# A change to a kernel

A Trainium2 kernel in raw Bass. Each change is traced through the code before it is run; then its result is given, and at the end why.

## The inputs

From the reference program:

~~~python
D_MODEL = 1024
BATCH = 1
SEQ = 2048
DEPTH = 1
DEC_BATCH = 8
DEC_SEQ = 4
PAST_LEN = 8192
PAGE_SIZE = 128
HEAD_DIM = 64
D_SB = D_MODEL // 2
H_SB = D_SB // HEAD_DIM
CH_MLP = 128
D_MLP = D_MODEL - D_SB
G_MLP = D_MLP // CH_MLP
D_MIX = D_SB + D_MLP
D_IN = 3 * D_SB + 2 * D_MLP
CHUNK = 128
Q_BLOCK = 128
D_FF = 2816
CONV_W = 3
N_MOD = 6
SB_BIAS_INIT = -8.0
EPS = 1e-6
kernel_name = 'hymba_style_stickbreak_gmlp_convffn_step'
_drawn_inputs = setup_inputs
def setup_inputs(seed: int = 0) -> dict:
    key = jax.random.key(seed)
    ks = jax.random.split(key, 24)
    n_pages = PAST_LEN // PAGE_SIZE
    n_used = DEC_BATCH * n_pages
    n_pool = n_used + (n_used + 3) // 4
    nrm = jax.random.normal
    f32 = jnp.float32
    return {
        'x_prompt': nrm(ks[0], (BATCH, SEQ, D_MODEL), f32),
        'x_sample': nrm(ks[1], (DEC_BATCH, DEC_SEQ, D_MODEL), f32),
        'c_prompt': nrm(ks[2], (BATCH, D_MODEL), f32),
        'c_sample': nrm(ks[3], (DEC_BATCH, D_MODEL), f32),
        'cache_k': nrm(ks[4], (DEPTH, n_pool, PAGE_SIZE, H_SB, HEAD_DIM), f32),
        'cache_v': nrm(ks[5], (DEPTH, n_pool, PAGE_SIZE, H_SB, HEAD_DIM), f32),
        'state_conv': nrm(ks[6], (DEPTH, DEC_BATCH, CONV_W - 1, 2 * D_FF), f32),
        'page_table': jax.random.permutation(ks[7], n_pool)[:n_used].reshape(DEC_BATCH, n_pages).astype(jnp.int32),
        'norm1_g': 1.0 + 0.02 * nrm(ks[8], (DEPTH, D_MODEL), f32),
        'norm2_g': 1.0 + 0.02 * nrm(ks[9], (DEPTH, D_MODEL), f32),
        'w_ada': 0.5 * D_MODEL ** -0.5 * nrm(ks[10], (DEPTH, D_MODEL, N_MOD * D_MODEL), f32),
        'b_ada': 0.02 * nrm(ks[11], (DEPTH, N_MOD * D_MODEL), f32),
        'w_in': D_MODEL ** -0.5 * nrm(ks[12], (DEPTH, D_MODEL, D_IN), f32),
        'q_norm_g': 1.0 + 0.02 * nrm(ks[13], (DEPTH, HEAD_DIM), f32),
        'k_norm_g': 1.0 + 0.02 * nrm(ks[14], (DEPTH, HEAD_DIM), f32),
        'sb_bias': SB_BIAS_INIT + 0.5 * nrm(ks[23], (DEPTH, H_SB), f32),
        'v_norm_g': 1.0 + 0.02 * nrm(ks[15], (DEPTH, G_MLP, CH_MLP), f32),
        'w_s': CHUNK ** -0.5 * nrm(ks[16], (DEPTH, G_MLP, CHUNK, CHUNK), f32),
        'b_s': 1.0 + 0.1 * nrm(ks[17], (DEPTH, G_MLP, CHUNK), f32),
        'w_out': D_MIX ** -0.5 * nrm(ks[18], (DEPTH, D_MIX, D_MODEL), f32),
        'w_up': D_MODEL ** -0.5 * nrm(ks[19], (DEPTH, D_MODEL, 2 * D_FF), f32),
        'conv_w': CONV_W ** -0.5 * nrm(ks[20], (DEPTH, CONV_W, 2 * D_FF), f32),
        'conv_b': 0.02 * nrm(ks[21], (DEPTH, 2 * D_FF), f32),
        'w_down': D_FF ** -0.5 * nrm(ks[22], (DEPTH, D_FF, D_MODEL), f32),
    }
def setup_inputs(seed=0):
    import zlib
    import numpy as np
    out = dict(_drawn_inputs(seed))
    spreads = {}
    factors = {'cache_k': 8.0,
     'cache_v': 8.0,
     'norm1_g': 2.974,
     'norm2_g': 8.318,
     'q_norm_g': 8.0,
     'k_norm_g': 7.886,
     'sb_bias': 4.58,
     'v_norm_g': 8.252,
     'b_s': 3.68,
     'conv_b': 8.0}
    for name, (base, spread) in spreads.items():
        noise = np.random.default_rng([zlib.crc32(name.encode()), seed]).standard_normal(out[name].shape)
        drawn = base * np.exp(spread * noise) if base else spread * noise
        out[name] = __import__('jax').numpy.asarray(drawn.astype(out[name].dtype))
    for name, factor in factors.items():
        out[name] = (out[name] * factor).astype(out[name].dtype)
    return out
~~~

## The kernel

This version passes the check below. Parts that the changes do not touch are left out, as marked.

~~~python
import concourse.bass as bass
from concourse import mybir
from contextlib import ExitStack
F32 = mybir.dt.float32
BF16 = mybir.dt.bfloat16
I32 = mybir.dt.int32
ALU = mybir.AluOpType
ACT = mybir.ActivationFunctionType
AX = mybir.AxisListType
P = 128
D = 1024
KT = D // P
SEQ = 2048
NSEQ, TS = 8, 4
S = NSEQ * TS
H, HD = 8, 64
DSB = H * HD
# ... lines 18 to 23 left out
CT = 512
NCH = SEQ // CT
# ... lines 26 to 30 left out
def next_inputs(nc, sem, ctx):
    return {"w": ctx.enter_context(nc.sbuf_tensor("in_w", [P, KT, DIN], F32)),
            "hT": ctx.enter_context(nc.sbuf_tensor("in_hT", [P, 2, KT, 2 * P], F32)),
            "hs": ctx.enter_context(nc.sbuf_tensor("in_hs", [P, KT, S], F32)),
            "w_loaded": {kind: sem("in_w_loaded_" + kind) for kind in IN_COLUMNS},
            "sq": ctx.enter_context(nc.sbuf_tensor("in_sq", [P, 2 * DSB], F32)), "rs": ctx.enter_context(nc.sbuf_tensor("in_rs", [P, 2 * P], F32)),
# ... lines 37 to 45 left out
def prepare(nc, sem, a, k, nxt):
    with ExitStack() as ctx:
# ... lines 48 to 67 left out
        x0, sq, rs = nxt["hT"][:, 0, :, :], nxt["sq"], nxt["rs"]
# ... lines 69 to 106 left out
        def _(act):
# ... lines 108 to 125 left out
            act.activation(rs[:], pS[:, 0:2 * P], ACT.Sqrt, scale=1.0 / D, bias=k["eps"][:]).then_inc(x_rooted, 1)
# ... lines 127 to 174 left out
        def _(dve):
            dve.memset(cT[:], 0.0).then_inc(cT_zero, 1)
            dve.wait_ge(c_silu, 1)
            dve.tensor_tensor(c_rows[:], c_rows[:], c_sig[:], ALU.mult).then_inc(c_silu, 1)
# ... lines 179 to 182 left out
            dve.reciprocal(rs[:], rs[:]).then_inc(x_inverted, 1)
# ... lines 184 to 228 left out
    before, late = None, ([], [], [])
# ... lines 230 to 258 left out
        before = p
    return events + [("turn", before, "k"), ("copy", before, "k")]
def ordinals(events):
    seen, at = {}, {}
    for event in events:
        seen[event[0]] = seen.get(event[0], 0) + 1
        at[event] = seen[event[0]]
# ... lines 266 to 315 left out
    at = GROUP_ORDER.index(p)
    return GROUP_ORDER[at - 1] if at else None
def project_in(nc, sem, a, k, nxt, dr, out):
    with ExitStack() as ctx:
# ... lines 320 to 326 left out
        sq, rs = nxt["sq"], nxt["rs"]
# ... lines 328 to 335 left out
        prod_done, taken, added = sem("in_product_done"), sem("in_product_taken"), sem("in_product_added")
        squared, folded, statted, rooted, inverted = (sem("in_" + n) for n in ("x_squared", "x_folded", "x_summed", "x_rooted", "x_inverted"))
        scaled, h_ready, hs_ready = sem("in_x_scaled"), sem("in_h_ready"), sem("in_h_sample_ready")
        sums_ready, diffs_ready = sem("in_sums_ready"), sem("in_diffs_ready")
# ... lines 340 to 349 left out
        def tiles(p):
# ... lines 351 to 353 left out
        def prod(product):
            return IN_PRODUCTS.index(product) + 1
# ... lines 356 to 387 left out
        def _(sp):
# ... lines 389 to 400 left out
            def store_cols(use, p):
# ... lines 402 to 405 left out
                sp.dma_start(dst, src[:, :, 0:tiles(p) * size(p)]).then_inc(stored[use], 16)
# ... lines 407 to 427 left out
            for event in IN_EVENTS:
                name, *which = event
                if name == "mul" and which[1:] in (["v", 1], ["g", "s"]):
                    p, kind, part = which
                    if part == 1 and p + 2 < NPAIR:
                        sp.wait_ge(prod_done, prod((p, "v", 1)))
# ... lines 434 to 453 left out
        def _(pe):
            def multiply(p, kind, part):
# ... lines 456 to 462 left out
                if part == "s":
# ... lines 464 to 467 left out
                    for n, (half, kt) in enumerate(left + right):
                        first, final = n in (0, KT), n in (KT - 1, KT + len(right) - 1)
# ... lines 470 to 475 left out
                    last.then_inc(prod_done, 1)
# ... lines 477 to 481 left out
                if kind == "u" and part == 6:
                    pe.wait_ge(sums_ready, 4 * p + 4)
                if kind == "v":
# ... lines 485 to 487 left out
                    last.then_inc(prod_done, 1)
                    return
                if p == 0 and part in (6, 7, 4):
                    pe.wait_ge(diffs_ready, 4 * (IN_KINDS.index(kind)) + {6: 3, 7: 3, 4: 4}[part])
# ... lines 492 to 496 left out
                last.then_inc(prod_done, 1)
# ... lines 498 to 504 left out
            for event in IN_EVENTS:
# ... lines 506 to 545 left out
                elif name == "turn":
                    p, use = which
                    R = size(p)
                    if use == "om":
                        pe.wait_ge(om_ready, om_count(p, tiles(p) - 1))
# ... lines 551 to 562 left out
        def _(act):
            def free_raw(p, kind):
# ... lines 565 to 568 left out
                if kind == "u" and p != SAMPLE:
                    before = NPAIR - 2 if earlier == SAMPLE else earlier
                    act.wait_ge(turn_done, TURN_AT[before, "om", tiles(before) - 1])
# ... lines 572 to 584 left out
            def take(p, kind, part):
# ... lines 586 to 589 left out
                act.wait_ge(prod_done, prod(product))
# ... lines 591 to 613 left out
            for event in IN_EVENTS:
# ... lines 615 to 630 left out
                elif name == "root":
# ... lines 632 to 635 left out
                    act.activation(rs[:, 0:n], pS[:, 0:n], ACT.Sqrt, scale=1.0 / D, bias=k["eps"][:]).then_inc(rooted, 1)
                elif name == "modulate":
# ... lines 638 to 640 left out
                    for kt in range(KT):
                        tile = hT[:, p % 2, kt, :]
                        act.activation(tile, tile, ACT.Identity, scale=k["gain"][:, 0, kt, 0:1], bias=k["mod"][:, kt, 0:1]).then_inc(h_ready, 1)
# ... lines 644 to 658 left out
                elif name == "hroot":
# ... lines 660 to 665 left out
                    act.activation(hroot[at, 0:n], hss[at, 0:n], ACT.Sqrt, scale=1.0 / per, bias=k["eps"][at, :]).then_inc(hroot_ready, 1)
                elif name == "copy":
# ... lines 668 to 679 left out
                    for t in range(tiles(p)):
# ... lines 681 to 683 left out
                        if use == "q":
                            act.activation(into, src, ACT.Identity, scale=k["qg"][:, 0:1]).then_inc(copied, 1)
# ... lines 686 to 691 left out
        def _(dve):
            def add(p, kind, part):
                product = (p, kind, part)
                t, half, ahead = {2: (0, 0, 1), 7: (1, 1, 5), 3: (0, 1, 6)}[part]
                dve.wait_ge(prod_done, prod(product))
# ... lines 697 to 699 left out
            for event in IN_EVENTS:
# ... lines 701 to 712 left out
                elif name == "tdiff":
# ... lines 714 to 717 left out
                    for i, (into, one, two) in enumerate(((T3, B22, B12), (B12, B12, B11), (T2, B22, B12), (T4, B21, T2))):
                        if i:
                            dve.wait_ge(diffs_ready, n + i)
                        dve.tensor_tensor(into, one, two, ALU.subtract).then_inc(diffs_ready, 1)
                elif name == "invert":
# ... lines 723 to 725 left out
                    dve.reciprocal(rs[:, 0:n], rs[:, 0:n]).then_inc(inverted, 1)
                    if p == SAMPLE:
                        dve.wait_ge(inverted, IN_AT[event])
                        dve.tensor_tensor(hs[:], hs[:], rs[:, 0:S].unsqueeze(1).to_broadcast([P, KT, S]), ALU.mult).then_inc(hs_ready, 1)
# ... lines 730 to 741 left out
                elif name == "hnorm":
# ... lines 743 to 752 left out
                    dve.tensor_tensor(tile, tile, hrstd[at, 0:n].unsqueeze(2).to_broadcast([R, n, e]), ALU.mult).then_inc(normed, 1)
# ... lines 754 to 769 left out
        def _(pool):
            for event in IN_EVENTS:
# ... lines 772 to 777 left out
                elif name == "scale":
                    p = which[0]
                    pool.wait_ge(inverted, IN_AT["invert", p])
                    for half in range(2):
                        tile = hT[:, p % 2, halfk * half:halfk * half + halfk, :]
                        pool.tensor_tensor(tile, tile, rs[:].unsqueeze(1).to_broadcast([P, halfk, 2 * P]), ALU.mult).then_inc(scaled, 1)
                elif name == "sums":
# ... lines 785 to 788 left out
                    if p:
                        pool.wait_ge(prod_done, prod((p - 1, "k", 3)))
                    pool.tensor_tensor(S1, A21, A22, ALU.add).then_inc(sums_ready, 1)
                    pool.tensor_tensor(S3, A11, A21, ALU.subtract).then_inc(sums_ready, 1)
                    pool.wait_ge(sums_ready, 4 * p + 1)
                    pool.tensor_tensor(S2, S1, A11, ALU.subtract).then_inc(sums_ready, 1)
                    pool.wait_ge(sums_ready, 4 * p + 3)
                    pool.tensor_tensor(S4, A12, S2, ALU.subtract).then_inc(sums_ready, 1)
                elif name == "gain":
# ... lines 798 to 807 left out
                    pool.tensor_tensor(tile, tile, by, ALU.mult).then_inc(gained, 1)
# ... lines 809 to 813 left out
LEFT_ROWS = 4
# ... lines 815 to 824 left out
def attend_prompt(nc, sem, a, k, dr, out, sa):
# ... lines 826 to 830 left out
    def row_end(n):
        place = n // 2 % (LEFT_ROWS // 2)
# ... lines 833 to 835 left out
        at = row_end(n) - (i + 1) * P
# ... lines 837 to 841 left out
    with ExitStack() as ctx:
# ... lines 843 to 940 left out
        def _(act):
# ... lines 942 to 948 left out
            with act.Fori(0, TURNS) as it:
                for s in range(NS + LAG + 1):
                    if s < NS:
# ... lines 952 to 957 left out
                        for into, sign, scale, ready in ((go, 1, -QK_SCALE, go_ready), (stop, 0, QK_SCALE, stop_ready)):
                            for e in range(2):
                                ins = act.activation(into[:, s % RS, e, c:KC], pZ[:, s % 2, e, c:KC], ACT.Sigmoid, scale=scale,
# ... lines 961 to 976 left out
        def _(dve):
# ... lines 978 to 985 left out
            with dve.Fori(0, TURNS) as it:
                dve.wait_ge(stop_ready, NS * it + 2)
                dve.tensor_scalar(bias[:], k["bias"][:, :, bass.ds(2 * PAIRS * it, 2 * PAIRS)], 1.0, None, ALU.mult).then_inc(bias_ready, 1)
                for s in range(NS + LAG):
# ... lines 990 to 994 left out
                    if s < NS:
# ... lines 996 to 1000 left out
                        for e in range(2):
# ... lines 1002 to 1004 left out
                            dve.tensor_tensor_scan(left[:, e, x0:x1][:, ::-1], go[:, r, e, c:KC][:, ::-1], other, first,
                                                   ALU.mult, ALU.bypass).then_inc(left_ready, 1)
        @block.gpsimd
        def _(pool):
            with pool.Fori(0, TURNS) as it:
                for s, (p, n, i, lo, hi) in enumerate(steps):
                    c, (x0, x1) = KC - (hi - lo), span(s)
                    pool.wait_ge(stop_ready, NS * it + s + 3)
                    for e in range(2):
                        pool.wait_ge(left_ready, 2 * (NS * it + s) + e + 1)
                        w = stop[:, s % RS, e, c:KC]
                        pool.tensor_tensor(w, w, left[:, e, x0 + 1:x1 + 1], ALU.mult).then_inc(w_ready, 1)
# ... lines 1017 to 1023 left out
class SampleAttention:
    def __init__(self, nc, sem, sb, a, k, dr, out):
# ... lines 1026 to 1039 left out
        self.go_ready, self.stop_ready, self.carried = sem("s_go_ready"), sem("s_stop_ready"), sem("s_carried")
# ... lines 1041 to 1047 left out
    def sp_inputs(self, sp):
        cols = lambda t: self.dr[t][0:DSB, SEQ:SEQ + S].rearrange("(r p) q -> p r q", p=P)
        sp.dma_start(self.qraw[:], cols("qT")).then_inc(self.in_loaded, 16)
        sp.dma_start(self.knew[:], cols("kT")).then_inc(self.in_loaded, 16)
# ... lines 1052 to 1138 left out
    def act_gates(self, act, c0, z):
        act.activation(self.go[:, c0:ZC], z, ACT.Sigmoid, scale=-QK_SCALE, bias=self.k["bias_s"][:, 1:2]).then_inc(self.go_ready, 1)
        act.activation(self.stop[:, c0:ZC], z, ACT.Sigmoid, scale=QK_SCALE, bias=self.k["bias_s"][:, 0:1]).then_inc(self.stop_ready, 1)
# ... lines 1142 to 1152 left out
    def dve_new(self, dve):
        for g in range(2):
            self.dve_weights(dve, g, g, ZC - TS)
            dve.tensor_copy(self.left[:, g, 0:1], self.left[:, g, ZC - TS:ZC - TS + 1]).then_inc(self.carried, 1)
            dve.wait_ge(self.wT_done, g + 1)
            self.dve_move(dve, slice(0, TS), 1, g)
    def dve_weights(self, dve, Z, g, c0):
# ... lines 1160 to 1162 left out
        dve.tensor_tensor_scan(back(left, c0, ZC), back(self.go, c0, ZC), back(self.go, c0, ZC), left[:, ZC:ZC + 1],
                               ALU.mult, ALU.bypass).then_inc(self.left_ready, 1)
        dve.wait_ge(self.left_ready, Z + 1)
        dve.wait_ge(self.stop_ready, Z + 1)
        dve.tensor_tensor(self.stop[:, c0:ZC], self.stop[:, c0:ZC], left[:, c0 + 1:ZC + 1], ALU.mult).then_inc(self.w_ready, 1)
    def dve_move(self, dve, r, n, g):
        dve.tensor_copy(self.wT[r, 0:n, :].rearrange("p j q -> p (j q)"), self.pZ[g][r, ZC:ZC + n * P]).then_inc(self.wT_read, 1)
    def dve_piece(self, dve, N, i):
        m, g = N // 2, N % 2
        if i == WEIGH:
            dve.tensor_copy(self.left[:, g, ZC:ZC + 1], self.left[:, g, 0:1]).then_inc(self.carried, 1)
            dve.wait_ge(self.carried, N + 3)
# ... lines 1175 to 1193 left out
CW = CT + S
OUT, UP, DOWN = "out", "up", "down"
HALVES = KT // 2
# ... lines 1197 to 1199 left out
def block_order():
    units = [(OUT, p, 0) for p in range(HALVES)]
    after = {f: [(DOWN, f - 10, 0)] for f in range(10, 14)}
    after.update({18: [(DOWN, 0, 1)], 19: [(DOWN, 1, 1)], 21: [(DOWN, 2, 1), (DOWN, 3, 1)] + [(DOWN, p, 2) for p in range(HALVES)]})
    for f in range(FT):
        units += [(UP, f, 0)] + after.get(f, [])
    return units
BLOCKS = block_order()
LAST = BLOCKS[-1]
def unit_order():
    units = []
    for c in range(NCH):
# ... lines 1212 to 1216 left out
    return units + [(NCH - 1,) + LAST]
UNIT = unit_order()
NU = len(UNIT)
AT_UNIT = {unit: n for n, unit in enumerate(UNIT)}
PLAIN = {n: at for at, n in enumerate(n for n, unit in enumerate(UNIT) if unit[0] == NCH - 1 and unit[1] != UP)}
def depth(n):
    _, kind, _, g = UNIT[n]
    return min(KT, FT - KT * g) // 2 if kind == DOWN else HALVES
def is_carried(n):
    return UNIT[n][1:] == LAST and n < NU - 1
def opens_stage(c):
    return AT_UNIT[c, OUT, 0, 0]
def product_order():
# ... lines 1230 to 1236 stand in the diff
                order.append((n - 1, 4))
# ... lines 1238 to 1246 stand in the diff
assert len(PRODUCTS) == len(set(PRODUCTS)) == 7 * NU
PROD_AT = {np: at + 1 for at, np in enumerate(PRODUCTS)}
TAKEN = [(n, p) for n, p in PRODUCTS if UNIT[n][1] == UP and p in (1, 4, 6, 5)]
TAKE_AT = {np: at + 1 for at, np in enumerate(TAKEN)}
ADD_AT = {np: at + 1 for at, np in enumerate(np for np in PRODUCTS if np not in TAKE_AT)}
DIFFS = [(UP, 0), (DOWN, 0), (DOWN, 1), (DOWN, 2), (OUT, 0)]
DIFF_AT = {key: 4 * n for n, key in enumerate(DIFFS)}
# ... lines 1254 to 1257 left out
    return sum(1 for at in range(HALVES * c + q + 1) if x_slot(at // HALVES, at % HALVES) == x_slot(c, q))
def stage_plan(c, steps):
    last = c == NCH - 1
    events = []
    follow = {}
    at = lambda *block: AT_UNIT[(c,) + block]
    for key, places in (((DOWN, 0), (((UP, 9, 0), 5), ((UP, 9, 0), 3), ((UP, 10, 0), 6), ((UP, 10, 0), 7))),
                        ((DOWN, 1), (((UP, 17, 0), 5), ((UP, 17, 0), 3), ((UP, 18, 0), 6), ((UP, 18, 0), 7))),
                        ((DOWN, 2), (((DOWN, 3, 1), 6), ((DOWN, 3, 1), 5), ((DOWN, 3, 1), 7), ((DOWN, 3, 1), 3)))):
        for i, (unit, p) in enumerate(places):
            follow[at(*unit), p] = ("diff", key, i)
    if not last:
        places = ((1, 2), (1, 7), (2, 2), (2, 7)) if c < NCH - 2 else ((2, 2), (2, 6), (2, 7), (2, 3))
        for i, (q, p) in enumerate(places):
            follow[at(DOWN, q, 2), p] = ("diff", (OUT, 0), i)
    final = at(OUT, HALVES - 1, 0)
    carried = AT_UNIT[(c - 1,) + LAST] if c else None
    up = at(UP, 0, 0)
# ... lines 1276 to 1293 stand in the diff
            events.append((follow[n, p], 0.0))
        if p == 4 and UNIT[n][1] == OUT and UNIT[n][2] < HALVES - 1:
            events.append((("square", UNIT[n][2]), 0.0))
        events += [(event, 0.0) for event in marks.get((n, p), ())]
    pieces = [(q, i) for q in steps for i in (SCORE, WEIGH, MOVE, SUM)]
    close = at(DOWN, 2, 1) if NSTEP - 1 in steps else NU
    total = sum(cost for event, cost in events if event[0] != "mul" or event[1] < close)
    plan, spent, placed, since = [], 0.0, 0, 9
    held = False
    for event, cost in events:
        plan.append(event)
        spent += cost
        if event == ("mul", final, 1):
            held = True
        if event == ("mul", up, 1):
# ... lines 1309 to 1326 left out
PLANS = [stage_plan(c, STEPS[c]) for c in range(NCH)]
def finish_layer(nc, sem, a, k, dr, out, sa):
    with ExitStack() as ctx:
        sb = lambda name, shape, dt=F32: ctx.enter_context(nc.sbuf_tensor("ff_" + name, shape, dt))
        w = sb("w", [P, RING, 2 * D])
        act_in = sb("act_in", [P, KT, CW])
        diff = {kind: sb("diff_" + kind, [P, 3, HALVES, CW // 2]) for kind in (UP, DOWN)}
# ... lines 1334 to 1336 left out
        rs = sb("rs", [P, CW])
# ... lines 1338 to 1342 left out
        at = 2 * NSEQ * 2 * FT
# ... lines 1344 to 1348 left out
        prod_done, taken, added = sem("ff_product_done"), sem("ff_product_taken"), sem("ff_product_added")
        squared, summed, rooted, inverted = sem("ff_squared"), sem("ff_summed"), sem("ff_rooted"), sem("ff_inverted")
        scaled_dve, scaled_pool, h_ready, hs_ready = sem("ff_scaled_dve"), sem("ff_scaled_pool"), sem("ff_h_ready"), sem("ff_h_sample_ready")
        sums_ready, diffs_ready = sem("ff_sums_ready"), sem("ff_diffs_ready")
# ... lines 1353 to 1357 left out
        def width(c):
            return CW if c == NCH - 1 else CT
        def taps_width(c):
            return CW + NEAR if c == NCH - 1 else CT
        def x_of(c, d):
            return x[:, x_slot(c, d % HALVES), d // HALVES, :]
        def prod(n, p):
            return PROD_AT[n, p]
        def ups(c, f):
            return FT * c + f
        def diffs_made(c, kind, g, n):
            if kind == OUT:
                c -= 1
            return 4 + 4 * len(DIFFS) * c + DIFF_AT[kind, g] + n
# ... lines 1372 to 1382 left out
        def moving_of(c, kind, g):
            W, H = width(c), width(c) // 2
            n = min(KT, FT - KT * g) // 2 if kind == DOWN else HALVES
            src, first = (hidden, KT * g % HT) if kind == DOWN else (act_in, 0)
            lo, hi = slice(first, first + n), slice(first + n, first + 2 * n)
            T2, T3, T4 = (diff[UP if kind == UP or g == 2 else DOWN][:, q, 0:n, 0:H] for q in range(3))
            return src[:, lo, 0:H], src[:, lo, H:W], src[:, hi, 0:H], src[:, hi, H:W], T2, T3, T4
        def load_w(eng, n):
            if n >= RING:
                eng.wait_ge(prod_done, prod(n - RING, 4))
            m = 4 * depth(n) * P
            eng.dma_start(w[:, n % RING, 0:m], a["w_units"][BLOCKS.index(UNIT[n][1:])][:, 0:m]).then_inc(w_loaded[n % RING], 16)
        def w_landed(eng, n):
            eng.wait_ge(w_loaded[n % RING], 16 * (n // RING + 1))
        def prompt_half(c, half):
# ... lines 1398 to 1404 stand in the diff
            H = width(UNIT[n][0]) // 2
            return pB[2 * (n % 2)][:, 0:H], pB[2 * (n % 2) + 1][:, 0:H]
        def columns(c):
            return slice(CT * c, CT * c + width(c))
        block = ctx.enter_context(nc.Block())
        @block.sync
        def _(sp):
            cat = dr["catT"].rearrange("(r p) q -> p r q", p=P)
            sp.dma_start(act_in[:, :, 0:CT], cat[:, :, 0:CT]).then_inc(in_loaded, 16)
            for c in range(NCH - 1):
# ... lines 1415 to 1419 left out
            sp.dma_start(act_in[:, :, CT:CW], cat[:, :, SEQ:SEQ + S]).then_inc(ins_loaded, 16)
            sp.dma_start(halo_s.rearrange("p f b r -> p (f b r)"), a["state_cols"]).then_inc(st_loaded, 16)
            sp.wait_ge(halo_out, 2 * FT * NCH)
# ... lines 1423 to 1427 left out
        def _(pe):
            def multiply(n, p):
                c, kind, q, g = UNIT[n]
# ... lines 1431 to 1433 left out
                opens = (q == 0)
                if p == 1:
# ... lines 1436 to 1438 left out
                    if opens and kind == OUT:
                        pe.wait_ge(in_loaded, 16 * c + 16)
                    if opens and kind == UP:
                        pe.wait_ge(rooted, 2 * c + 2)
                        pe.wait_ge(h_ready, 2 * KT * c + HALVES)
                    if opens and kind == DOWN:
                        pe.wait_ge(hid_ready, ups(c, KT * g + depth(n)))
                if p == 2:
                    if n >= 2:
                        drained(pe, n - 2, 3)
                    if opens and kind == UP:
                        pe.wait_ge(h_ready, 2 * KT * c + KT)
                    if opens and kind == DOWN:
                        pe.wait_ge(hid_ready, ups(c, KT * g + 2 * depth(n)))
                if p == 6:
                    if opens:
                        pe.wait_ge(diffs_ready, diffs_made(c, kind, g, 2))
# ... lines 1456 to 1461 stand in the diff
                        pe.wait_ge(diffs_ready, diffs_made(c, kind, g, 3))
                    drained(pe, n, 6)
                if p == 3:
                    drained(pe, n, 5)
                if p == 4:
                    if opens:
                        pe.wait_ge(diffs_ready, diffs_made(c, kind, g, 4))
# ... lines 1469 to 1475 left out
                last.then_inc(prod_done, 1)
            def sum_squares(c, half, d):
                H = width(c) // 2
                return pe.matmul(sa.pZ[half][:, 0:H], k["ones"][:], hidden[:, SQ + d, half * H:half * H + H], start=d == 0, stop=d == KT - 1)
            def sum_folded(c):
                pe.wait_ge(sa.wT_read, 2 + (STEPS[c].start if c < NCH - 1 else NSTEP) + sa_placed(c))
                if c == NCH - 1:
# ... lines 1483 to 1494 left out
            for c in range(NCH):
# ... lines 1496 to 1509 left out
        def _(act):
            x_cols = a["x_cols"].rearrange("(r p) q -> p r q", p=P)
            y_cols = out["y_cols"].rearrange("(r p) q -> p r q", p=P)
            def load_in(c):
                act.wait_ge(prod_done, prod(AT_UNIT[c - 1, UP, FT - 1, 0], 4))
                src = dr["catT"].rearrange("(r p) q -> p r q", p=P)[:, :, CT * c:CT * c + CT]
                act.dma_start(act_in[:, :, 0:CT], src).then_inc(in_loaded, 16)
# ... lines 1517 to 1521 left out
            def store_y(n):
                c, kind, q, g = UNIT[n]
                drained(act, n, 4)
                act.dma_start(y_cols[:, q:KT:HALVES, columns(c)], x[:, x_slot(c, q), :, 0:width(c)]).then_inc(y_stored[x_slot(c, q)], 16)
            def square(c, q):
                drained(act, AT_UNIT[c, OUT, q, 0], 4)
                for d in (q, HALVES + q):
                    last = act.activation(hidden[:, SQ + d, 0:width(c)], x_of(c, d)[:, 0:width(c)], ACT.Square)
                last.then_inc(squared, 1)
            def root(c, half):
                H = width(c) // 2
                act.wait_ge(summed, 2 * c + half + 1)
                act.activation(rs[:, half * H:half * H + H], sa.pZ[half][:, 0:H], ACT.Sqrt, scale=1.0 / D, bias=k["eps"][:]).then_inc(rooted, 1)
            def modulate(c, half):
                cols = prompt_half(c, half)
                for kt in range(KT):
# ... lines 1538 to 1540 left out
                    else:
                        act.wait_ge(scaled_dve, n)
                    act.activation(act_in[:, kt, cols], act_in[:, kt, cols], ACT.Identity, scale=k["gain"][:, 1, kt, 0:1],
                                   bias=k["mod"][:, 24 + kt, 0:1]).then_inc(h_ready, 1)
            def last_tap(c, f, half):
                ft = half * FT + f
                if c == NCH - 1:
# ... lines 1548 to 1555 left out
                act.activation(conv[:, f % 2, half, 0:taps_width(c)], raw[:, f % 2, half, 2:2 + taps_width(c)], ACT.Identity,
                               scale=k["vecT"][:, 196 + ft:197 + ft], bias=k["vecT"][:, 64 + ft:65 + ft]).then_inc(convolved, 1)
# ... lines 1558 to 1568 left out
            def collect(n, p):
                c, kind, f, g = UNIT[n]
                W, H = width(c), width(c) // 2
# ... lines 1572 to 1574 left out
                if p == 1 and earlier is not None and (kind, f) != (UP, 1):
                    drained(act, n - 1, 3)
                    last_tap(c, earlier, 0)
                if kind == UP and p in (1, 6, 5, 4):
                    act.wait_ge(prod_done, prod(n, p))
# ... lines 1580 to 1583 left out
                if p == 4 and kind == UP:
# ... lines 1585 to 1600 left out
            for c in range(NCH):
                for kind, *which in PLANS[c]:
                    if kind == "mul":
                        n, p = which
                        collect(n, p)
                        block = UNIT[n][1:]
                        if (block, p) == ((DOWN, 2, 1), 2) and c + 1 < NCH:
                            load_in(c + 1)
                        if p == 4:
                            if n + RING < NU:
                                load_w(act, n + RING)
                            if block[0] == DOWN and block[2] == 2:
                                store_y(n)
                        if p == 3 and c + 1 < NCH and UNIT[n][0] == c and block[0] == DOWN and block[2] == 2:
                            load_x(c + 1, block[1])
                        if p == 3 and c and block == (OUT, 0, 0):
                            load_x(c, HALVES - 1)
                    elif kind == "square":
# ... lines 1619 to 1625 stand in the diff
            for q in range(HALVES):
                act.wait_ge(y_stored[x_slot(NCH - 1, q)], 16 * x_turn(NCH - 1, q))
            act.wait_ge(y_stored[x_slot(NCH - 2, HALVES - 1)], 16 * x_turn(NCH - 2, HALVES - 1))
        @block.vector
        def _(dve):
            def difference(c, key, i):
                kind, g = key
# ... lines 1633 to 1635 left out
                if i == 0:
                    if kind == OUT:
                        dve.wait_ge(in_loaded, 16 * c + 16)
                        if c == NCH - 1:
                            dve.wait_ge(ins_loaded, 16)
                    elif kind == UP:
                        dve.wait_ge(h_ready, 2 * KT * c + 2 * KT)
                        if c == NCH - 1:
# ... lines 1644 to 1646 left out
                else:
                    dve.wait_ge(diffs_ready, diffs_made(c, kind, g, i if i < 3 else 2))
                if kind == UP:
                    dve.wait_ge(prod_done, prod(AT_UNIT[c, OUT, HALVES - 1, 0], 4))
                    if c and i:
                        dve.wait_ge(prod_done, prod(AT_UNIT[(c - 1,) + LAST], (0, 6, 7, 4)[i]))
                elif kind == OUT and c:
                    dve.wait_ge(prod_done, prod(AT_UNIT[c - 1, DOWN, HALVES - 1, 1], 4))
                elif kind == DOWN and g == 0:
                    dve.wait_ge(prod_done, prod(AT_UNIT[c, OUT, HALVES - 1, 0], 4))
                elif kind == DOWN and g == 1:
                    if i:
                        dve.wait_ge(prod_done, prod(AT_UNIT[c, DOWN, HALVES - 1, 0], (0, 6, 7, 4)[i]))
                elif kind == DOWN:
                    dve.wait_ge(prod_done, prod(AT_UNIT[c, UP, FT - 1, 0], 4))
                into, one, two = ((B12, B12, B11), (T2, B22, B12), (T3, T2, B11), (T4, B21, T2))[i]
                dve.tensor_tensor(into, one, two, ALU.subtract).then_inc(diffs_ready, 1)
            def add_gated(n, p):
                c, kind, q, g = UNIT[n]
                W, H = width(c), width(c) // 2
# ... lines 1667 to 1670 left out
                dve.wait_ge(prod_done, prod(n, p))
# ... lines 1672 to 1683 left out
                into = x_of(c, d)[:, lo:hi]
                dve.scalar_tensor_tensor(into, bank[:, 0:hi - lo], mod, into, ALU.mult, ALU.add).then_inc(added, 1)
# ... lines 1686 to 1692 left out
            def gate_sample(n, first):
                c, kind, q, g = UNIT[n]
# ... lines 1695 to 1697 left out
                dve.tensor_tensor(part, part, by, ALU.mult).then_inc(part_ready, 1)
# ... lines 1699 to 1701 left out
            def square_last(n, p):
                c, H, q = UNIT[n][0], width(UNIT[n][0]) // 2, HALVES - 1
                parts = {2: ((q, 0),), 4: ((KT - 1, 0),), 3: ((q, 1), (KT - 1, 1))}.get(p, ())
                for d, half in parts:
                    drained(dve, n, p)
                    if c == NCH - 1 and half:
                        dve.wait_ge(gated_s, HALVES)
                    cols = slice(half * H, half * H + H)
                    dve.tensor_tensor(hidden[:, SQ + d, cols], x_of(c, d)[:, cols], x_of(c, d)[:, cols], ALU.mult).then_inc(squared_dve, 1)
            def combine(n, p):
                c, kind, f, g = UNIT[n]
                W, H = width(c), width(c) // 2
# ... lines 1714 to 1718 left out
                if kind != UP:
# ... lines 1720 to 1722 left out
                elif p in (2, 7, 3):
                    dve.wait_ge(prod_done, prod(n, p))
# ... lines 1725 to 1729 left out
            def first_taps(c, f, half):
# ... lines 1731 to 1734 left out
                for i in (1, 0):
                    tap = k["vecT"][:, 108 + FT * 2 * i + ft:109 + FT * 2 * i + ft]
                    if i == 0:
                        dve.wait_ge(tapped, 4 * ups(c, f) + 2 * half + 1)
                    cv = conv[:, f % 2, half, 0:taps_width(c)]
                    dve.scalar_tensor_tensor(cv, raw[:, f % 2, half, i:i + taps_width(c)], tap, cv, ALU.mult, ALU.add).then_inc(tapped, 1)
            def invert(c, half):
                H = width(c) // 2
# ... lines 1743 to 1754 stand in the diff
                h4 = h_s.rearrange("p t (b s) -> p t b s", s=TS)
                first = x_slot(NCH - 1, 0)
                dve.tensor_tensor(by_pair(h_s), x[:, first:first + HALVES, :, CT:CW],
                                  rs[:, CT:CW].unsqueeze(1).unsqueeze(1).to_broadcast([P, HALVES, 2, S]), ALU.mult).then_inc(hs_ready, 1)
                for n, (by, op) in enumerate(((k["gain"][:, 1, :, 1:9], ALU.mult), (k["mod"][:, 24:32, 1:9], ALU.add))):
                    dve.wait_ge(hs_ready, n + 1)
                    dve.tensor_tensor(h4, h4, by.unsqueeze(3).to_broadcast([P, KT, NSEQ, TS]), op).then_inc(hs_ready, 1)
            sa.dve_new(dve)
            dve.memset(halo[:], 0.0).then_inc(halo_zero, 1)
            for i in range(4):
                difference(-1, (OUT, 0), i)
            for c in range(NCH):
                for kind, *which in PLANS[c]:
                    if kind == "mul":
# ... lines 1769 to 1778 stand in the diff
                        sa.dve_sum(dve)
                    elif kind == "sa_end":
                        sa.dve_end(dve)
        @block.gpsimd
        def _(pool):
            def weight_sums(n):
                A11, A12, A21, A22, S2, S3, S4 = weights_of(n)
                w_landed(pool, n)
                if n >= 2:
                    pool.wait_ge(prod_done, prod(n - 2, 3))
                pool.tensor_tensor(S3, A11, A21, ALU.subtract).then_inc(sums_ready, 1)
                pool.tensor_tensor(A21, A21, A22, ALU.add).then_inc(sums_ready, 1)
                pool.wait_ge(sums_ready, 4 * n + 2)
                pool.tensor_tensor(S2, A21, A11, ALU.subtract).then_inc(sums_ready, 1)
                pool.wait_ge(sums_ready, 4 * n + 3)
                pool.tensor_tensor(S4, A12, S2, ALU.subtract).then_inc(sums_ready, 1)
            def gated(c, f):
                pool.wait_ge(sig_done, ups(c, f) + 1)
                pool.wait_ge(tapped, 4 * ups(c, f) + 4)
                sg = raw[:, f % 2, 0, 0:taps_width(c)]
                pool.tensor_tensor(sg, sg, conv[:, f % 2, 0, 0:taps_width(c)], ALU.mult).then_inc(silu_ready, 1)
                pool.wait_ge(silu_ready, ups(c, f) + 1)
                if c == NCH - 1:
                    near = lambda t: t[:, 2 + CW:2 + CW + NEAR].rearrange("p (b s) -> p b s", s=TS + 2)[:, :, 0:TS]
                    into = hidden[:, f % HT, CT:CW].rearrange("p (b s) -> p b s", s=TS)
                    pool.tensor_tensor(into, near(raw[:, f % 2, 0, :]), near(conv[:, f % 2, 1, :]), ALU.mult)
                pool.tensor_tensor(hidden[:, f % HT, 0:CT], sg[:, 0:CT], conv[:, f % 2, 1, 0:CT], ALU.mult).then_inc(hid_ready, 1)
            def scale(c):
                for half in range(2):
                    cols = prompt_half(c, half)
                    pool.wait_ge(inverted, 2 * c + half + 1)
                    for kt in range(1, KT, 2):
                        pool.tensor_tensor(act_in[:, kt, cols], x_of(c, kt)[:, cols], rs[:, cols], ALU.mult).then_inc(scaled_pool, 1)
            def fold(c, q):
                W = width(c)
                pool.wait_ge(squared, HALVES * c - c + q + 1)
                for n, d in enumerate((q, HALVES + q)):
                    if d:
                        at = FOLDS * c + 2 * q + n - 1
                        if at > FOLDS * c:
                            pool.wait_ge(folded, at)
# ... lines 1820 to 1831 stand in the diff
                    gated(c, UNIT[n - 1][2])
OUTPUTS = {
    "y_cols": (D, SEQ + S), "k_p": (1, 1, SEQ, H, HD), "v_p": (1, 1, SEQ, H, HD),
    "k_s": (1, NSEQ, TS, H, HD), "v_s": (1, NSEQ, TS, H, HD), "gv_s": (1, NSEQ, TS, G, P),
    "conv_p_cols": (P, 4 * FT), "conv_s_cols": (P, 4 * NSEQ * FT),
}
SCRATCH = {"qT": (DSB, SEQ + S), "kT": (DSB, SEQ + S), "catT": (D, SEQ + S)}
def decoder_step(nc, a, dr, out):
    with ExitStack() as ctx:
# ... lines 1841 to 1848 left out
        sb = lambda name, shape, dt=F32: ctx.enter_context(nc.sbuf_tensor(name, shape, dt))
# ... lines 1850 to 1853 left out
def weight_units(np, w_out, w_up, w_down):
    blocks = np.zeros((len(BLOCKS), P, 2 * D), np.float32)
    for j, (kind, q, g) in enumerate(BLOCKS):
        weights, pair = {OUT: (w_out, D // 2), UP: (w_up, DFF), DOWN: (w_down, D // 2)}[kind]
        r0, n = KT * P * g, min(KT, FT - KT * g) if kind == DOWN else KT
        cols = np.stack([weights[0, r0:r0 + n * P, h * pair + q * P:h * pair + q * P + P] for h in range(2)])
        blocks[j, :, 0:2 * n * P] = cols.reshape(2, n, P, P).transpose(2, 0, 1, 3).reshape(P, -1)
# ... lines 1861 to 1878 left out
def kernel(**inputs):
# ... lines 1880 to 1889 left out
    dr = {n: nc.dram_tensor("scratch_" + n, s, F32).ap() for n, s in SCRATCH.items()}
# ... lines 1891 to 1893 left out
~~~

## The check

Each version is built for the chip and then run in the instruction-level simulator with its race detector on. The run must end, and the outputs must be finite and agree with the reference within bounds. A version can fail by a data race, a semaphore race, a deadlock, NaN or inf, wrong values, a read of memory that it has not written, or a refusal by the build. The simulator fills memory that was never written with NaN and refuses most reads of bytes that still belong to an earlier tile. The race detector takes semaphore waits and drains, with what follows from them, as order. Queue order serves between TensorE's matmuls and transposes, except in the row-tile case below; on another engine it does not order a compute instruction's write after an earlier compute instruction's read, whatever the distance. It also counts as data races, when nothing orders them, two engines on one PSUM bank and 32-partition quadrant, reads included; two matmuls from different row tiles of one tiling mode into one bank and quadrant; and two Pool instructions in which different Q7 cores both read or both write the same 16 partitions, the cores being counted from each operand's start partition. A wait on an engine's compute instruction covers its earlier compute instructions. Most reads of SBUF or PSUM bytes last written under another tensor's name are refused, padding included.

## Change 1, to the kernel above

~~~diff
--- before.py
+++ after.py
@@ -1230,7 +1230,8 @@
     order = []
     for n, (c, kind, q, g) in enumerate(UNIT):
         if kind == UP and q == 0:
-            order += [(n, 1), (n + 1, 1), (n, 2), (n + 1, 2)]
+            order += [(n, 1), (n + 1, 1), (n, 2), (n + 1, 2), (n, 5), (n + 1, 5), (n, 6), (n, 3), (n, 7), (n + 1, 6), (n, 4), (n + 1, 3), (n + 1, 7)]
+            continue
         elif (kind, q) != (UP, 1):
             order.append((n, 1))
             if n and not is_carried(n):
@@ -1238,9 +1239,9 @@
             order.append((n, 2))
         if kind == OUT and q == HALVES - 1:
             order += [(n, p) for p in (6, 5, 7, 4, 3)]
-        else:
+        elif (kind, q) != (UP, 1):
             order += [(n, p) for p in (6, 5, 7, 3)]
-        if (kind == UP and q == 0) or is_carried(n) or n == NU - 1:
+        if is_carried(n) or n == NU - 1:
             order.append((n, 4))
     return order
 PRODUCTS = product_order()
@@ -1276,18 +1277,20 @@
     marks = {}
     marks[final, 7] = [("sumsq", 0)]
     roots = [(kind, half) for half in range(2) for kind in ("sumsq_end", "root")]
-    diffs = [("diff", (UP, 0), i) for i in range(4)]
+    scale = lambda half, *tiles: [("scale", half, kt) for kt in tiles]
     if c:
-        marks[carried, 1] = roots + [("scale", 0)]
-        marks[carried, 2] = [("scale", 1)]
-        marks[carried, 6] = [("scale_s",)]
-        marks[carried, 7] = diffs[0:1]
-        marks[carried, 3] = diffs[1:2]
-        marks[carried, 4] = diffs[2:3]
-        marks[up, 2] = diffs[3:4]
+        marks[carried, 1] = roots + [("invert", 0)]
+        marks[carried, 2] = scale(0, 0)
+        marks[carried, 6] = scale(0, 2, 4)
+        marks[carried, 5] = scale(0, 6) + [("modulate", 0)]
+        marks[carried, 7] = [("invert", 1)]
+        marks[carried, 4] = scale(1, *range(0, KT, 2)) + [("modulate", 1)]
     else:
-        marks[final, 3] = roots + [("scale", 0), ("scale", 1)] + diffs[0:2]
-        marks[up + 1, 2] = diffs[2:4]
+        marks[final, 3] = roots
+        for half in range(2):
+            marks[final, 3] += [("invert", half)] + scale(half, *range(0, KT, 2)) + [("modulate", half)]
+    for i, place in enumerate(((up, 2), (up + 1, 2), (up, 5), (up + 1, 5))):
+        marks[place] = [("diff", (UP, 0), i)]
     for n, p in PRODUCTS[PROD_AT[opens_stage(c), 1] - 1:PROD_AT[opens_stage(c + 1), 1] - 1 if c + 1 < NCH else None]:
         events.append((("mul", n, p), 0.0 if c == 0 and n < 2 else 1.75 * depth(n) / HALVES))
         if (n, p) in follow:
@@ -1398,7 +1401,7 @@
             H = width(c) // 2
             return slice(H, CT) if half else slice(0, H)
         def tap_at(n, at):
-            return (6, 5, 7)[at] if UNIT[n][1:3] == (UP, 1) else (1, 2, 6)[at]
+            return (3, 7, 7)[at] if UNIT[n][1:3] == (UP, 1) else (1, 2, 6)[at]
         def up_before(n):
             return UNIT[n - 1][2] if n and UNIT[n - 1][1] == UP else None
         def banks_of(n):
@@ -1456,6 +1459,10 @@
                     pe.wait_ge(sums_ready, 4 * n + 4)
                     drained(pe, n, 1)
                 if p == 5:
+                    if opens and kind == UP:
+                        pe.wait_ge(diffs_ready, diffs_made(c, kind, g, 1))
+                    if kind == UP and q < 2:
+                        pe.wait_ge(sums_ready, 4 * n + 2)
                     drained(pe, n, 2)
                 if p == 7:
                     if opens:
@@ -1619,7 +1626,7 @@
                         square(c, *which)
                     elif kind == "root":
                         root(c, *which)
-                    elif kind == "scale":
+                    elif kind == "modulate":
                         modulate(c, *which)
                     elif kind == "sa":
                         sa.act_piece(act, *which)
@@ -1743,12 +1750,13 @@
                 cols = slice(half * H, half * H + H)
                 dve.wait_ge(rooted, 2 * c + half + 1)
                 dve.reciprocal(rs[:, cols], rs[:, cols]).then_inc(inverted, 1)
-            def scale(c, half):
-                invert(c, half)
-                dve.wait_ge(inverted, 2 * c + half + 1)
+            def scale(c, half, kt):
+                if kt == 0:
+                    dve.wait_ge(inverted, 2 * c + half + 1)
                 cols = prompt_half(c, half)
-                for kt in range(0, KT, 2):
-                    dve.tensor_tensor(act_in[:, kt, cols], x_of(c, kt)[:, cols], rs[:, cols], ALU.mult).then_inc(scaled_dve, 1)
+                dve.tensor_tensor(act_in[:, kt, cols], x_of(c, kt)[:, cols], rs[:, cols], ALU.mult).then_inc(scaled_dve, 1)
+                if (half, kt) == (1, KT - 2) and c == NCH - 1:
+                    scale_sample()
             def scale_sample():
                 by_pair = lambda t: t.rearrange("p (h q) s -> p q h s", h=2)
                 h_s = act_in[:, :, CT:CW]
@@ -1769,10 +1777,10 @@
                         combine(*which)
                     elif kind == "diff":
                         difference(c, *which)
+                    elif kind == "invert":
+                        invert(c, *which)
                     elif kind == "scale":
                         scale(c, *which)
-                    elif kind == "scale_s" and c == NCH - 1:
-                        scale_sample()
                     elif kind == "sa":
                         sa.dve_piece(dve, *which)
                     elif kind == "sa_sum":
@@ -1820,12 +1828,12 @@
                         pool.tensor_tensor(hidden[:, SQ, 0:W], hidden[:, SQ, 0:W], hidden[:, SQ + d, 0:W], ALU.add).then_inc(folded, 1)
             weight_sums(0)
             for n, (c, kind, q, g) in enumerate(UNIT):
-                if is_carried(n):
-                    scale(c + 1)
                 if c == 0 and (kind, q) == (UP, 0):
                     scale(0)
                 if n + 1 < NU:
                     weight_sums(n + 1)
+                if is_carried(n):
+                    scale(c + 1)
                 if kind == OUT and q:
                     fold(c, q - 1)
                 if n and UNIT[n - 1][1] == UP:
~~~

### Trace

1. The hunks, in order.
 - `product_order`: at (UP,0), thirteen products of units n and n+1 are listed and `continue` follows; (UP,1) loses its own tail; the final `(n, 4)` keeps only carried or last units.
 - `stage_plan`: marks become "invert", per-tile "scale" and "modulate"; the UP,0 diffs move to (up,2), (up+1,2), (up,5), (up+1,5).
 - `tap_at`: for (UP,1) it becomes (3, 7, 7).
 - PE p == 5: waits on `diffs_ready` and `sums_ready` are added.
 - ACT: "scale" becomes "modulate".
 - DVE: `scale(c, half, kt)` with a separate "invert"; `scale_sample` follows the last tile.
 - Pool: `scale(c + 1)` comes after `weight_sums(n + 1)`.

2. Product count. For n = (UP,0) the list has n: 1, 2, 5, 6, 3, 7, 4 (seven) and n+1: 1, 2, 5, 6, 3, 7 (six). Product (n+1, 4) comes from the following unit through `order.append((n - 1, 4))`, under `if n and not is_carried(n)`. `BLOCKS` puts nothing between (UP,0) and (UP,1), as `after` starts at 10, so n+1 is (UP,1). When (UP,1) is visited, the first `if` fails, the `elif (kind, q) != (UP, 1)` fails, the OUT test fails and the new `elif` fails, so nothing is added. Unit (UP,2) then adds (n,1), (n-1,4), (n,2). The sum is 7 per unit and the assertion holds. At c > 0 the carried LAST unit of the stage before sits near OUT,3 and UP,0; it adds its own 4 through `is_carried(n)`. Its exact place is in left-out lines 1212 to 1216.

3. Does the unit ahead of (UP,0) keep its product 4? Before, (UP,0) added no `(n - 1, 4)` either; its first branch was likewise exclusive. For c = 0 the unit ahead is (OUT,3), whose list (6,5,7,4,3) holds its own 4. For c > 0 it is the carried unit or (OUT,3), both covered.

4. PE dependencies for the new order. Matrices: `into, one, two = ((B12, B12, B11), (T2, B22, B12), (T3, T2, B11), (T4, B21, T2))`. Difference 0 overwrites B12 in place, so B12 must already have been read by its raw users. Product 1 uses the B11 side and product 2 the B21 side, by the waits on `h_ready` halves. Product 5 uses the changed B12 (diff count 1) and an A sum: S1 is put in A21 by `tensor_tensor(A21, A21, A22, ALU.add)`, second of four increments. The added `diffs_made(c, kind, g, 1)` and `4 * n + 2` match that. For unit n+1, opens is false (`q == 0`), but PE is in order and (n,5) has already waited for the diff. Could a semaphore count for sums 4n+2 be met without S1? S3 and S1 are increments 1 and 2 of Pool; the third follows a wait on 4n+2. It closes.

5. Products 6, 3, 7, 4. Product 6 waits `diffs_made(...,2)` and `4 * n + 4`-type sums. Order (n,5),(n+1,5),(n,6),(n,3),(n,7): product 7 waits diff 3 and product 4 diff 4 on opening units. Product 3 stands between 6 and 7, and it needs `drained(pe, n, 5)`. Before, the order for unit 0 was 1,2,6,5,7,3,4. If product 3 uses A22 with T4, B22 or S4, does it need a wait that came from 7 or 4 earlier? In the old tail product 3 came after 7. Product 3 follows the pattern "A12-type sum times B22": S4 = A12 − S2 times B22. S4 is the fourth sum, and p == 6 waits `4 * n + 4` for every unit by the hunk context. B22 is raw and was covered by `h_ready` KT plus the diff wait of `2 * KT * c + 2 * KT` on i == 0. Thus (n,5)'s diff wait already brings both. For unit n+1: (n+1,6) precedes (n+1,3). It closes.

6. PSUM banks. `banks_of`: unit n uses 2·(n % 2) and +1, so two units interleaved use four disjoint banks. Product bank alternates: 1→a, 2→b, 5 waits `drained(pe, n, 2)`, 6 waits `drained(pe, n, 1)`, 3 waits `drained(pe, n, 5)`. Product 7 by the old order 6,5,7 waits something on 6: printed context shows `drained(pe, n, 6)` under p == 7. Product 4 waits on 7 presumably, in lines 1469 onward. New order per unit: 1,2,5,6,3,7,4. So bank a: 1,6,7,4 and bank b: 2,5,3. Order inside each bank is unchanged. Unit n+2's product 1 against (n,4): (n,4) precedes (n+1,3), and PE's next unit p == 1 waits in left-out lines; p == 2 has `drained(pe, n - 2, 3)`.

7. Drained counts. `TAKEN` follows product order for p in (1, 4, 6, 5) and `ADD_AT` the rest. ACT and DVE walk PLANS, built from `PRODUCTS`, so counts agree. In `collect`, each UP product 1, 6, 5, 4 is a take; does 5 before 6 break accumulation? Products 1, 6, 5, 4 on ACT and 2, 7, 3 on DVE in Winograd form: U2 = P1+P6, U3 = U2+P7, U4 = U2+P5, then 4 and 3. Line 1580 to 1600 decide how ACT's copies feed DVE's adds; these lines are left out. The analogous input projection maps `{2: (0, 0, 1), 7: (1, 1, 5), 3: (0, 1, 6)}`: 2 needs 1; 7 needs 5; 3 needs 6. In the new order 5 and 6 both precede 3 and 7, so such pairings hold if waits are by `TAKE_AT`. An order-sensitive chain, with 3 running before 7, is possible in principle: old tails give 7 then 3 for both units, except in the OUT case 7, 4, 3.

8. Taps. `tap_at` for (UP,1) gives (3,7,7), replacing (6,5,7); the previous unit up_before = unit 0. First taps for unit 0 need its raw complete, which ends at (n,4) on one half and (n,3), (n,7) on others. New places (n+1,3) and (n+1,7) follow (n,4). In `collect` the ACT code `if p == 1 and earlier is not None and (kind, f) != (UP, 1)` treats (UP,1) apart; its other branch lies in lines left out. The values at index 1 and 2 both are 7; the events there are dispatched by equality per function, so one product may serve two. On ACT, `collect(n, p)` gets all plan muls, so p = 3 and 7 arrive. A cycle question: DVE `first_taps` half 0, at (n+1,3), waits ACT `convolved`; ACT precedes nothing on that. Closed as far as printed.

9. DVE diffs against PE. Diff 0 at (up,2) on DVE after combine of (up,2); `wait_ge(h_ready, 2*KT*c + 2*KT)` is met by ACT "modulate" events, all before up. B12 in place overwritten: who reads B12 raw? Product 2 with B21, 1 with B11; neither reads B12. Diff i waits `prod(carried LAST, (0, 6, 7, 4)[i])`, earlier products. Diff 1 at (up+1,2): DVE combine waits PE (up+1,2), which precedes (up,5) that needs only diff 0. Diff 2 at (up,5): the "mul" event with p = 5 on DVE does no wait for UP. Diff 3 at (up+1,5). PE (up,6) needs diff count 2, T2; (up,7) diff count 3, (up,4) diff count 4. All DVE events precede in order (up,6)'s combine; no cycle.

10. rs and modulate. "invert" 0 at (carried,1), "scale" tiles 0; 2,4; 6 then modulate 0; invert 1 at (carried,7); scale half 1 and modulate at (carried,4). DVE increments `scaled_dve` in kt order, four per half, as ACT expects. Half 1 waits `inverted` at kt 0 only; later kt follow on the same engine. The `rooted` waits exist in `invert`. ACT has root for both at (carried,1), before modulate 0. Pool's odd tiles wait `inverted` themselves.

11. Pool order for c+1. At the carried n, `weight_sums(n + 1)` now precedes `scale(c + 1)`. `weight_sums(n+1)` waits `w_landed` and `prod(n - 1, 3)`. If n+1 is (UP,0), n−1 is (OUT,3), product 3 precedes the carried unit or lies in it; no dependence on scale. The load of slot n+1 waits product 4 of n+1−RING, older. Then at n+1 = (UP,0), `weight_sums(up + 1)` waits `prod(carried, 3)`; fine. At (UP,1), `weight_sums(up+2)` waits `prod(up, 3)`; before that PE needs sums of up+1, made already. Then `gated(c, unit 0)` at n = up+1 follows: it waits `tapped`, from (n+1,7). PE needs `weight_sums(up+2)` for (up+2,6), already made. `w_landed(up+2)` with a load ACT issued long before. At c = 0, `scale(0)` precedes `weight_sums(up+1)`; scale waits `inverted`, from DVE at (OUT,3)'s product 3; no cycle.

12. `act_in` writes versus readers: the carried DOWN unit reads `hidden`, not `act_in`; OUT products of stage c read `act_in` and all ended before `rooted`. `scale_sample` reads x columns CT:CW, rs half 1 after `inverted`; `hs_ready` chain has waits at n+1. The first instruction in scale_sample reads x gated by DVE; `gated_s` waits were taken in `square_last`. The last scale call comes at half 1, and `dve.wait_ge(inverted, ...)` at kt 0 covers rs. The diff DVE wait for hs_ready sits in lines 1644 to 1646.

13. Diff scratch: UP diffs use `diff[UP]`; stage c's OUT and (DOWN,2) also use it. Carried LAST is (DOWN,3,2), g = 2, using `diff[UP]`; the waits (0,6,7,4) protect T2, T3, T4. For i = 0 no scratch is written. These stand unchanged.

14. Weighing. Riskiest is the reordered product 5 ahead of 6 with B12 and the A21 sum; the added `diffs_made(c, kind, g, 1)` and `sums_ready, 4 * n + 2` cover both. The unseen combine and tap dispatch leave a remainder, mostly wrong values or a race through 3 before 7. The forecast is that the version passes.

Verdict before the run: it passes the check (chance of passing: 72 in 100).

### Result

The version failed with a data race.

~~~text
RaceCondition: Single-core race (core 0)
WRITE(ff_sums) without proper synchronization with prior op READ(ff_sums) which is PE instruction #4422, but this WRITE is only synchronized with PE instructions through #4421.
Prior Instruction I-25294 :  PE Matmult wait:S[ff_product_taken]>=5 out=[dt.float32@ff_pB0_set:[[512, 128], [1, 256]]] in=[dt.float32@ff_diff_up_set+1088:[[3264, 128], [1, 256]], dt.float32@ff_sums_set+512:[[3072, 128], [1, 128]]] start_tensor_calc=False stop_tensor_calc=False tile_size=(128, 128) tile_position=(0, 0) 
Current Instruction I-39777 :  PL TensorTensor wait:S[ff_product_done]>=36 out=[dt.float32@ff_sums_set+512:[[3072, 128], [1, 512]]] in=[dt.float32@ff_w_set:[[6144, 128], [1, 512]], dt.float32@ff_w_set+1024:[[6144, 128], [1, 512]]] op=AluOpType.subtract  update:S[ff_sums_ready]++1
~~~

## Trying a fix

Pool's subtract (current instruction) rewrites `S3` at `ff_sums+512` after waiting for `ff_product_done` 36; PE #4422 (prior, waiting for `ff_product_taken` 5) still reads it. The four OUT units of c = 0 give 28 products; the new list continues (4,1), (5,1), (4,2), (5,2), (4,5), (5,5), (4,6), (4,3), (4,7), so (4,3) is 36 and (4,7) is 37. The takes (4,1), (5,1), (4,5), (5,5), (4,6) make 5, which fits product 7's `drained(pe, n, 6)`. `weight_sums(6)` waits for `prod(n - 2, 3)`, formerly after product 7. The change's `(n, 3), (n, 7)` and `(n + 1, 3), (n + 1, 7)` reversed that for both UP units. Pool must await the later of 3 and 7; mending this wait keeps the new order and covers both units, in every stage.

~~~diff
--- before.py
+++ after.py
@@ -1794,5 +1794,5 @@
                 w_landed(pool, n)
                 if n >= 2:
-                    pool.wait_ge(prod_done, prod(n - 2, 3))
+                    pool.wait_ge(prod_done, max(prod(n - 2, 3), prod(n - 2, 7)))
                 pool.tensor_tensor(S3, A11, A21, ALU.subtract).then_inc(sums_ready, 1)
                 pool.tensor_tensor(A21, A21, A22, ALU.add).then_inc(sums_ready, 1)
~~~

Waits become 37 for unit 6 and 41 for unit 7, and move likewise in the later stages; elsewhere product 3 stays the later one. Products 6, 7 and 3, the likely readers of the sums, are then all covered. No deadlock should arise, because both products of unit n - 2 precede every product of unit n from (UP,2) on. The main risk is a second fault in the unprinted ACT and DVE tap dispatch at the new places 3 and 7. Chance of passing: 73 in 100.

The patched version passed the check.

The run confirms that waiting for the later of 3 and 7 removes the race and that no printed or unprinted tap dispatch fails the check; the patched version was not run on a chip. It cures the fault without surplus order. The wait in `weight_sums` for two units per stage now names one product later than in the racing version. The lines that give each product its operands are left out: the message shows the read of `S3` by product 7, and for the other readers the try rests on the run. Listing 7 before 3 for both units would also meet the old wait, but was not run.

## Why change 1 failed

A wait on one product protects a reused buffer by itself only if no reader of the buffer comes after that product. `weight_sums(n)` reuses the slot of unit n − 2, and PE completes its products in queue order. Before the change every unit ran product 3 after 6 and 7, so its completion stood for all of them.

A chip can be harmed too: the Trainium skill's architecture page says that engines run independently and unsynchronised access to one memory is a real hazard. Product 7 of unit 4 could then read unit 6's S3 in place of its own.

The trace in hindsight. Step 11 went wrong. It met the deciding line, with "`weight_sums(n+1)` waits `w_landed` and `prod(n - 1, 3)`" and "`weight_sums(up+2)` waits `prod(up, 3)`", but tested it only for deadlock. It did not ask whether product 3 was still the last reader of the slot.

Step 5 had already written the order "(n,6),(n,3),(n,7)" and noted that product 3 formerly came after 7. It asked only what product 3 needs, not which wait used its completion as a proxy for 7. Steps 7 and 14 named 3 before 7 as a remainder, but tied it to combining and taps.

Numbering the printed order list against the printed wait gives 36 and 37 before any run. The product count of step 2 holds. Step 13 holds a side error that played no part in the failure: `diff[UP if kind == UP or g == 2 else DOWN]` gives the OUT units, whose g is 0, the DOWN scratch and not `diff[UP]`.

To carry over. When a change reorders products, check every wait on one product that stands for all readers of a reused buffer, and confirm that in the new order no reader comes after that product, unless another wait covers that reader.
